# A change to a kernel

A Trainium2 kernel in raw Bass. Each change is traced through the code before it is run; then its result is given, and at the end why.

## The inputs

From the reference program:

~~~python
D_MODEL = 1024
BATCH = 1
SEQ = 256
DEPTH = 2
N_A = DEPTH // 2
N_B = DEPTH - N_A
CONV_W = 3
N_HEADS = 8
HEAD_DIM = D_MODEL // N_HEADS
BLOCK = 256
TOPK = 3
Q_CHUNK = 32
ROT_DIM = HEAD_DIM // 4
ROPE_THETA = 500000.0
MEM_LEN = 256
MEM_HEADS = 4
MEM_HEAD_DIM = D_MODEL // MEM_HEADS
D_FF = ((8 * D_MODEL + 3 * 256 - 1) // (3 * 256)) * 256
EPS = 1e-6
DEPTH_2 = 1
DN_HEADS = 8
DN_HEAD_DIM = 128
DN_WIDTH = DN_HEADS * DN_HEAD_DIM
CONV_K = 5
CHUNK = 64
MLA_HEADS = 8
Q_LORA = 512
KV_LORA = 256
NOPE_DIM = 128
ROPE_DIM = 64
V_DIM = 128
QK_DIM = NOPE_DIM + ROPE_DIM
MLA_WIDTH = MLA_HEADS * V_DIM
ROPE_THETA_2 = 10000.0
Q_BLOCK = 128
N_EXPERTS = 16
CAPACITY_FACTOR = 2
D_EXPERT = 1024
N_BRANCHES = 2
N_MOD = 6
IN_SPLITS = (3 * DN_WIDTH,
             DN_WIDTH,
             2 * DN_HEADS,
             2 * DN_HEADS,
             Q_LORA,
             KV_LORA,
             ROPE_DIM,
             N_BRANCHES * D_MODEL)
N_IN = sum(IN_SPLITS)
def setup_inputs(seed=0):
    out = dict(first_inputs(seed))
    for name, value in second_inputs(seed + 1).items():
        if name != "x":
            out[name + "_2"] = value
    return out
def setup_inputs(seed=0):
    import zlib
    import numpy as np
    out = dict(_drawn_inputs(seed))
    spreads = {}
    factors = {'norm_mem': 8.0,
     'norm_memkv': 8.0,
     'norm_ffn': 3.278,
     'norm_final': 2.714,
     'kv_norm': 8.0,
     'b_mod_2': 4.165,
     'g_mix_2': 5.612,
     'a_log_2': 2.745,
     'dn_o_gain_2': 8.0,
     'q_gain_2': 8.0,
     'w_uq_2': 3.131,
     'kv_gain_2': 8.0,
     'g_ffn_2': 5.005}
    for name, (base, spread) in spreads.items():
        noise = np.random.default_rng([zlib.crc32(name.encode()), seed]).standard_normal(out[name].shape)
        drawn = base * np.exp(spread * noise) if base else spread * noise
        out[name] = __import__('jax').numpy.asarray(drawn.astype(out[name].dtype))
    for name, factor in factors.items():
        out[name] = (out[name] * factor).astype(out[name].dtype)
    return out
~~~

## The kernel

This version passes the check below. Parts that the changes do not touch are left out, as marked.

~~~python
import math
import concourse.bass as bass
import numpy as np
from concourse import mybir
ALU = mybir.AluOpType
ACT = mybir.ActivationFunctionType
F32 = mybir.dt.float32
F32R = mybir.dt.float32r
I32 = mybir.dt.int32
AX_X = mybir.AxisListType.X
P = 128
EPS = 1e-6
RING = 4
# ... lines 14 to 17 left out
SEQ = 256
D = 1024
KT = D // P
TT = SEQ // P
D_FF = 2816
FT = D_FF // P
ROT = 32
# ... lines 25 to 29 left out
ROPE_2 = 64
# ... lines 31 to 42 left out
    def do(self, fn, *after):
        self.n += 1
        def run(e):
            for sem, value in after:
                e.wait_ge(sem, value)
            fn(e).then_inc(self.sem, 1)
        self.ops.append(run)
        return (self.sem, self.n)
# ... lines 51 to 54 left out
        self.e, self.sem, self.base, self.k = e, sem, base, 0
# ... lines 56 to 59 left out
    def link_but_one(self, ins, last=False):
# ... lines 61 to 64 left out
def build(nc, A, out):
    sbuf_at = {}
    top = [0]
    def place(name, shape, dt, offset=None):
        size = 4 * int(np.prod(shape[1:]))
        if offset is None:
            offset = top[0]
            top[0] += (size + 31) // 32 * 32
        sbuf_at[name] = offset
        return nc.alloc_sbuf_tensor_at(name, list(shape), dt, offset=BASE + offset)
    BASE = (nc.sbuf_base + 63) // 64 * 64
    S = {n: nc.alloc_semaphore(n) for n in (
# ... lines 77 to 79 left out
    raw_in = [nc.alloc_semaphore(f"raw_in{s}") for s in range(RING)]
# ... lines 81 to 86 left out
    G = bank[:4]
    X = bank[4:]
    raw = [place(f"w_raw{s}", [P, CHUNK_W], F32) for s in range(RING)]
    whi = [place(f"w_hi{s}", [P, CHUNK_W], F32R) for s in range(RING)]
    wlo = [place(f"w_lo{s}", [P, CHUNK_W], F32R, offset=sbuf_at[f"w_raw{s}"]) for s in range(RING)]
    side = [place(f"w_mod{s}", [P, 2, D], F32) for s in range(RING)]
    ident = place("ident", [P, P], F32)
    ones = place("ones", [P, P], F32)
    vcol = place("vcol", [P, 256], F32)
    small = place("small", [P, 192], F32)
# ... lines 97 to 112 stand in the diff
        evac_a = 4
        evac_v = 4
        tiles = None
        bank = 0
    st = Stream()
    def all_used():
        return (S["chunk_used"], RING + st.n)
    def act_evacs():
        return (S["act_evac"], st.evac_a)
# ... lines 122 to 124 left out
    def finish(rows_done):
        stored = nc.alloc_semaphore("stored")
        waits = [all_used(), dve_evacs(), act_evacs(), (S["pool_done"], pool.n)]
# ... lines 128 to 153 left out
    def halves(parts):
        if len(parts) == 2:
            return parts
# ... lines 157 to 163 stand in the diff
        def run(e):
# ... lines 165 to 172 left out
            if beside:
                for c in range(n):
                    one(c, c % RING)
            else:
                loop(e, n, one)
# ... lines 178 to 183 stand in the diff
    def lo_split(e, m, slot):
        e.wait_ge(S["hi_ready"], m + 1)
        e.wait_ge(S["chunk_used"], m + 1)
        w = width_of(m)
        e.tensor_tensor(wlo[slot][:, 0:w], raw[slot][:, 0:w], whi[slot][:, 0:w].bitcast(F32),
# ... lines 189 to 192 left out
    def gemm(n, source, pe_chunk, act_chunk=None, dve_chunk=None, ready=(), act_ready=(),
             dve_ready=(), follow=AHEAD, act_links=0, dve_links=0, banks_of=None, width=CHUNK_W,
             bank0=None, beside=None):
        base = st.n
# ... lines 197 to 201 left out
        st.bank = (b0 + n) % RING
        by_dve = dve_chunk is not None and banks_of != "act"
        evac, e0 = (S["dve_evac"], ev) if by_dve else (S["act_evac"], ea)
        free = [list(bank_free[(b0 + c) % RING]) for c in range(RING)]
        for c in range(max(0, n - RING), n):
            bank_free[(b0 + c) % RING] = [(evac, e0 + c + 1)]
        def run_pe(e):
            for sem, value in ready:
# ... lines 210 to 232 left out
        def runner(split, chunk, waits, sem, evbase, links, chain):
            def run(e):
                def one(c, u):
                    splits(e, c, u, split)
                    if chunk is not None:
# ... lines 238 to 242 left out
                        chunk(e, c, (u + b0) % RING, ch).then_inc(sem, 1)
# ... lines 244 to 260 left out
    def chunk_in_parts(source, parts, bk=None, act_chunk=None, dve_chunk=None, act_ready=(), dve_ready=(), dve_links=0, by_dve=False, split_at=0):
        base, ea, ev, slot = st.n, st.evac_a, st.evac_v, st.n % RING
# ... lines 263 to 267 left out
        st.bank = (bk + 1) % RING
        free = list(bank_free[bk])
# ... lines 270 to 283 left out
        def run_act(e):
# ... lines 285 to 287 left out
            act_chunk(e, 0, bk, None).then_inc(S["act_evac"], 1)
# ... lines 289 to 312 left out
    def cols(W, width=256, first=0):
        K = W.shape[0]
        v = W.rearrange("(k p) n -> p k n", p=P)
        k = K // P
        def source(c, slot):
            return [(slot[:, 0:k * width].rearrange("p (k n) -> p k n", k=k),
                     v[:, :, bass.ds(c * width + first, width)])]
        return source
    def fm_chunk(bh, bl, width=256, kts=KT):
        def chunk(e, c, u, slot):
            for f in range(width // P):
                dst = G[u][:, f * SEQ:(f + 1) * SEQ]
                for k in range(kts):
                    if f == 0:
                        wait_tile(e, k)
                    lo, hi_ = k * width + f * P, k * width + (f + 1) * P
                    e.matmul(dst, whi[slot][:, lo:hi_], bh[:, k, :], start=(k == 0), stop=False)
                    e.matmul(dst, whi[slot][:, lo:hi_], bl[:, k, :], start=False, stop=False)
                    ins = e.matmul(dst, wlo[slot][:, lo:hi_], bh[:, k, :], start=False,
                                   stop=(k == kts - 1))
            return ins
        return chunk
    def tm_chunk(bh, bl, width=256, kts=KT):
        def chunk(e, c, u, slot):
            for t in range(TT):
                dst = G[u][:, t * width:(t + 1) * width]
                for k in range(kts):
                    if t == 0:
                        wait_tile(e, k)
                    xs = slice(t * P, (t + 1) * P)
                    w0, w1 = whi[slot][:, k * width:(k + 1) * width], wlo[slot][:, k * width:(k + 1) * width]
                    e.matmul(dst, bh[:, k, xs], w0, start=(k == 0), stop=False)
                    e.matmul(dst, bh[:, k, xs], w1, start=False, stop=False)
                    ins = e.matmul(dst, bl[:, k, xs], w0, start=False, stop=(k == kts - 1))
            return ins
# ... lines 348 to 369 left out
    def tm_pairs(bh, bl, pairs, width=256):
# ... lines 371 to 380 left out
    def copy_fm(dst):
        flat = dst.rearrange("p k t -> p (k t)")
        return lambda e, c, u, ch: e.activation(flat[:, bass.ds(c * BANK, BANK)], G[u][:, :], ACT.Copy)
    def copy_tm(dst, width=256, first=0):
# ... lines 385 to 387 left out
    def add_tm(dst, width=256):
        def chunk(e, c, u, ch):
            d = dst[:, :, bass.ds(c * width, width)]
            return e.tensor_tensor(d, d, G[u][:, :].rearrange("p (t n) -> p t n", t=TT), ALU.add)
# ... lines 392 to 396 left out
    for n_, k_ in VROWS:
# ... lines 398 to 404 left out
    misc = nc.alloc_semaphore("vectors_in")
# ... lines 406 to 415 stand in the diff
    act.raw(lambda e: e.dma_start(vrow[0:16, 0, :], A["norm_mix"].rearrange("a (k p) -> (a k) p", p=P)).then_inc(mix_in, 16))
    def load_vectors(e):
        for n_, k_ in VROWS[1:]:
# ... lines 419 to 424 left out
        for j, v_ in enumerate((A["b_mod_2"][:, 3 * D:4 * D], A["b_mod_2"][:, 4 * D:5 * D], A["g_ffn_2"])):
# ... lines 426 to 449 stand in the diff
    act.do(lambda e: e.activation(small[:, 160:161], neg_half[:, 0:1], ACT.Square), t_nh)
    for n_ in range(4):
        dve.raw(lambda e, n_=n_: e.memset(small[:, 179 + n_:180 + n_], 0.0).then_inc(S["act_evac"], 1))
        dve.raw(lambda e, n_=n_: e.memset(small[:, 168 + n_:169 + n_], 0.0).then_inc(S["dve_evac"], 1))
        dve.raw(lambda e, n_=n_: e.memset(small[:, 172 + n_:173 + n_], 0.0).then_inc(S["lo_ready"], 1))
    xfree = {0: None, 1: None, 2: None, 3: None}
# ... lines 456 to 458 left out
    def rstd_rows(src, ready, width, half=None, by_act=False):
# ... lines 460 to 462 left out
        a_ = dve.do(lambda e: e.tensor_tensor_reduce(
            out=xn[:, 0, 0:width], in0=src[:, 0, :], in1=src[:, 0, :], scale=1.0, scalar=0.0,
            op0=ALU.mult, op1=ALU.add, accum_out=ss[:, 0:1]), *ready)
# ... lines 466 to 478 left out
    def norm_rows(src, ready, half=None, by_act=False):
        rs, t = rstd_rows(src, ready, D, half, by_act)
        t0 = dve.do(lambda e: e.tensor_scalar(xn[:, 0, :], src[:, 0, :], rs[:, 0:1], None, ALU.mult), t)
# ... lines 482 to 496 left out
    def split_features(toks, gain, bias, free, also=(), into=None, behind=None, whole=None):
# ... lines 498 to 530 left out
    def norm_to_features(src, ready, gain, bias, free, vector=None, whole=None):
# ... lines 532 to 535 left out
        return split_features(turn_rows(xn, rows), gain, bias, free, whole=whole)
    def attention(heads, kts, scale, score, v, pbuf, ptbuf, ready, causal=None, free=(), vector=None, beside=None):
# ... lines 538 to 607 left out
        tp = softmax(0, ts)
# ... lines 609 to 625 left out
        xfree[0] = xfree[1] = t_soft[heads - 1]
        return tl
    xn_rope = place("xn_rope", [P, KT, SEQ], F32, offset=sbuf_at["xn"])
# ... lines 629 to 632 left out
    pb0 = place("pb0", [P, TT, SEQ], F32, offset=F0 + 32832)
    pb1 = place("pb1", [P, TT, SEQ], F32, offset=F0 + 34880)
    ptb = place("ptb", [P, 2, SEQ], F32, offset=F0 + 38976)
# ... lines 636 to 652 left out
    mod_used = nc.alloc_semaphore("mod_used")
    side_in = [nc.alloc_semaphore(f"mod_in{s}") for s in range(RING)]
# ... lines 655 to 658 left out
        n_ = MOD_ORDER.index(v_)
        def load(e):
            if n_:
                e.wait_ge(mod_used, 4 * (n_ - 1) + j + 1)
            e.dma_start(side[j][:, :, :], A["w_mod_2"][0].rearrange("(k p) n -> p k n", p=P)
                        [:, 2 * j:2 * j + 2, v_ * D:(v_ + 1) * D]).then_inc(side_in[j], 16)
        return load
    def modulate(v_, j):
        n_ = MOD_ORDER.index(v_)
        free = list(bank_free[3]) + [t_cw] if j == 0 else []
# ... lines 669 to 687 left out
    mem_in = nc.alloc_semaphore("mem_in")
# ... lines 689 to 691 left out
    for t_ in range(TT):
# ... lines 693 to 701 left out
    th = split_features(turned, lambda k: col("norm_mix", k), None, [t_gain])
# ... lines 703 to 720 left out
    gemm(4, cols(W), fm_chunk(h_hi, h_lo), act_chunk=copy_bc(0), ready=[th])
# ... lines 722 to 727 left out
    pairs = vpair[:, :].rearrange("r (p h) -> r h p", h=2)
# ... lines 729 to 733 left out
    for j, dst in enumerate((bpair[:, 0:8], bpair[:, 8:16], xgain)):
        dve.do(lambda e, j=j, dst=dst: e.tensor_copy(dst.rearrange("p (c h) -> p c h", h=2), by_pair[:, j, :, :]))
# ... lines 736 to 739 left out
    gemm(4, cols(W, first=D), fm_chunk(h_hi, h_lo), act_chunk=copy_bc(4))
    t_bc = act_evacs()
    def conv_chunk(e, c, u, ch):
        k0 = 2 * c
# ... lines 744 to 764 left out
    gemm(4, cols(W, first=2 * D), fm_chunk(h_hi, h_lo), dve_chunk=conv_chunk, dve_links=9,
         dve_ready=[t_bc, t_z0, t_vcol])
    t_conv_out = dve_evacs()
# ... lines 768 to 774 stand in the diff
    def mem_attention(l, features, into, key, vector):
        W = A["mem_w_kv"][l]
# ... lines 777 to 780 left out
        else:
            gemm(1, cols(W, first=D + 512), tm_chunk(*features), act_chunk=copy_tm(vv, first=512), act_ready=[x_ready],
                 beside={0: mod_load(4, 0)})
# ... lines 784 to 794 left out
        to = attention(4, 2, 256 ** -0.5, score, vv, (pb0, pb1), ptb, [act_evacs(), dve_evacs()], free=[all_used()],
                       vector=vector)
# ... lines 797 to 818 left out
        gemm(FT, source, fm_chunk(h_hi, h_lo), act_chunk=act_silu, dve_chunk=dve_gate, dve_links=2,
             ready=[tx], act_ready=[tx], dve_ready=[tx])
# ... lines 821 to 837 left out
    down_bank = nc.alloc_semaphore("down_bank")
# ... lines 839 to 842 left out
        free = [list(w) for w in bank_free]
        all_gated = dve_evacs()
        def chunk(e, c, u, slot):
            if c == 1:
                e.wait_ge(*all_gated)
            last = c == n - 1
            for kb in ([(kk, b) for b in DOWN_BANKS for kk in range(2)] if last else
                       [(kk, b) for kk in range(2) for b in DOWN_BANKS]):
                kk, b = kb
                if c == 0 and kk == 0:
                    for w in free[b]:
                        e.wait_ge(*w)
                k = 2 * c + kk
                for t_ in (b // 2,):
                    for hf in (b % 2,):
                        dst = G[2 * t_ + hf][:, :]
                        w0 = whi[slot][:, kk * D + hf * BANK:kk * D + (hf + 1) * BANK]
                        w1 = wlo[slot][:, kk * D + hf * BANK:kk * D + (hf + 1) * BANK]
                        xh, xl = a_hi[:, k, t_ * P:(t_ + 1) * P], a_lo[:, k, t_ * P:(t_ + 1) * P]
                        e.matmul(dst, xh, w0, start=(k == 0), stop=False)
                        e.matmul(dst, xh, w1, start=False, stop=False)
                        ins = e.matmul(dst, xl, w0, start=False, stop=(k == 2 * n - 1))
                if last and kk == 1 and b != DOWN_BANKS[-1]:
                    ins.then_inc(down_bank, 1)
            return ins
# ... lines 868 to 871 left out
    def gemm_straight(n, source, chunk, beside, held=0):
        base = st.n
        load_chunks(n, source, base, beside)
        def run_pe(e):
            for c in range(n):
                e.wait_ge(S["hi_ready"], base + c + 1)
                e.wait_ge(S["lo_ready"], RING + base + c + 1)
                chunk(e, c, c % RING, (base + c) % RING).then_inc(S["chunk_used"], 1)
# ... lines 880 to 887 left out
    def rope_fm(buf, tiles, tab, swap, rows, ready, tmp, first=0, between=None):
        n = (tiles + 1) // 2
        f = buf[0:rows, :, :].rearrange("p k t -> p (k t)")
        tf = tmp[0:rows, :, :].rearrange("p k t -> p (k t)")
        for j in range(n):
            kk = min(2, tiles - 2 * j)
            b = (first + j) % 4
            w = list(ready) + ([xfree[b]] if xfree[b] else [])
            cs = slice(j * BANK, j * BANK + kk * SEQ)
            tp = pe.do(lambda e, b=b, cs=cs, kk=kk: e.matmul(X[b][0:rows, 0:kk * SEQ], swap[:, :], f[:, cs],
                                                             start=True, stop=True), *w, t_swap)
            td = dve.do(lambda e, b=b, cs=cs, kk=kk: e.tensor_tensor(
                tf[:, cs].rearrange("p (k t) -> p k t", k=kk),
                X[b][0:rows, 0:kk * SEQ].rearrange("p (k t) -> p k t", k=kk),
                tab[:, 1:2, :].broadcast_to((rows, kk, SEQ)), ALU.mult), tp, t_rope, *ready)
            xfree[b] = td
            if between and j in between:
                between[j]()
        b3 = buf[0:rows, 0:tiles, :]
        t = dve.do(lambda e: e.tensor_tensor(b3, b3, tab[:, 0:1, :].broadcast_to((rows, tiles, SEQ)), ALU.mult), td, tp)
        return dve.do(lambda e: e.tensor_tensor(b3, b3, tmp[0:rows, 0:tiles, :], ALU.add), t)
    mem_attention(0, h2, (h_hi, h_lo), lambda k: kT[:, k, :], 1)
    tx, tx1, _ = ffn(0)
# ... lines 911 to 914 left out
    th = split_features(turned, lambda k: col("kv_norm", k), None, [all_used()])
# ... lines 916 to 923 left out
    for _ in v_first:
# ... lines 925 to 930 left out
    t_q = act_evacs()
# ... lines 932 to 941 left out
    for _ in k_first:
        pass
    for _ in keys2_part(1):
        pass
    def memory_parts():
        yield from keys2_part(2, bk=1)
        yield from keys2_part(3, bk=2)
        yield from values2_part(0, bk=0)
        yield from values2_part(1, bk=1)
# ... lines 951 to 953 left out
    to = attention(8, 1, 128 ** -0.5, score1, vv, (pb0, pb1), ptb, [t_q, t1, t_causal],
                   causal=causal, free=[all_used()], vector=0, beside={h: lambda: next(memory_side) for h in range(8)})
    gemm(4, cols(A["moba_w_o"][0]), tm_chunk(a_hi, a_lo), dve_chunk=add_tm(x), ready=[to])
    mem_attention(1, (h_hi, h_lo), h2, lambda k: keys2[k // 6][:, k % 6, :], 4)
    A0 = sbuf_at["a_hi"]
# ... lines 959 to 964 left out
    dtb = place("dtb", [P, 2, 16], F32, offset=KEEP + 128)
# ... lines 966 to 968 left out
    gt_in, gfin_in = nc.alloc_semaphore("gt_in"), nc.alloc_semaphore("gfin_in")
    def load_late(e):
        for w in mem_done:
            e.wait_ge(*w)
        for j, v_ in enumerate((2, 5)):
            e.dma_start(gtb[:, j, :], A["b_mod_2"][:, v_ * D:(v_ + 1) * D].broadcast_to((P, D))).then_inc(gt_in, 16)
        e.dma_start(gfin[:, :], A["norm_final"].rearrange("(a d) -> a d", a=1).broadcast_to((P, D))).then_inc(gfin_in, 16)
        for j, nm in enumerate(("a_log_2", "dt_bias_2")):
            e.dma_start(dtb[:, j, :], A[nm].rearrange("a b c -> a (b c)").broadcast_to((P, 16))).then_inc(gfin_in, 16)
    act.raw(load_late)
    def modulation_prepare():
        after = [all_used(), dve_evacs()]
        row = t_mod["row"]
        t0 = dve.do(lambda e: e.memset(mexp[:, :], 0.0), *after)
# ... lines 983 to 1010 left out
        xfree[0] = t
# ... lines 1012 to 1038 left out
    C_Z, C_B, C_CQ, C_CKV, C_KR, C_G = 3072, 4096, 4128, 4640, 4896, 4960
# ... lines 1040 to 1043 left out
    t_roots = pool.do(lambda e: e.tensor_tensor(roots[:, 2:4], vq[:, 2:4], neg_half[:, 0:2], ALU.pow), t, t_nh)
    t_root1 = pool.do(lambda e: e.tensor_tensor(roots[:, 0:2], vq[:, 0:2], neg_half[:, 0:2], ALU.pow), t_roots)
    t0 = dve.do(lambda e: e.tensor_scalar(nrow[:, 0, :], xn[:, 0, :], roots[:, 2:3], None, ALU.mult), t_roots)
    t1 = act.do(lambda e: e.activation(nrow[:, 1, :], xn[:, 1, :], ACT.Copy, scale=roots[:, 3:4]), t_roots)
    turned = turn_rows(nrow, [t0, t1])
    th = split_features(turned, lambda k: mcol[:, 1, k:k + 1], lambda k: mcol[:, 0, k:k + 1], [all_used()], also=[tcol])
    dve.raw(lambda e, m=st.n + AHEAD - 1: lo_split(e, m, m % RING))
    for t_ in range(TT):
        t_x0 = dve.do(lambda e, t_=t_: e.tensor_scalar(x[:, t_, :], xn[:, t_, :], roots[:, t_:t_ + 1], None, ALU.mult), t_root1, th)
    Win = A["w_in_2"][0]
    S0 = sbuf_at["w_mod0"]
    qn = place("qn", [P, 8, SEQ], F32, offset=F0 + 8192)
    kn = place("kn", [P, 8, SEQ], F32, offset=F0 + 16384)
# ... lines 1057 to 1064 stand in the diff
    ga = place("ga", [P, TT, D], F32, offset=S0 + 8256)
    zs = place("zs", [P, TT, D], F32, offset=S0 + 20544)
# ... lines 1067 to 1093 left out
    blk = place("blk", [P, P], F32, offset=KEEP + 1056)
# ... lines 1095 to 1102 left out
    conv_silu = nc.alloc_semaphore("conv_silu")
    class Conv:
# ... lines 1105 to 1117 left out
        def chunk(self, c, in_parts=False):
            if c == 0:
                for b in range(2):
                    for o_ in (0, SEQ + 2):
                        self.tz = dve.do(lambda e, b=b, o_=o_: e.memset(pad[:, b, :, o_:o_ + 2], 0.0), *self.free)
            self.padded[c] = (S["act_evac"], st.evac_a + 1)
            self.turned[c] = (S["dve_evac"], st.evac_v + 1)
            if c:
                Conv.silus += 1
                self.silu[c - 1] = (conv_silu, Conv.silus)
            def act_pad(e, c_, u, ch):
                if c:
                    self.silu_of(e, c - 1)
                if c >= 2:
                    e.wait_ge(*self.turned[c - 2])
                return e.activation(pad[:, c % 2, :, 2:2 + SEQ], G[u][:, :].rearrange("p (k t) -> p k t", k=2), ACT.Copy)
            def dve_conv(e, c_, u, ch):
                e.wait_ge(*self.padded[c])
                if c >= 2:
                    e.wait_ge(*self.silu[c - 2])
                for w in range(CONV2):
                    for f in range(2):
                        k = (c // 2) * 8 + self.h0 + (c % 2) * 2 + f
                        y = cy[:, c % 2, f, :]
                        src = pad[:, c % 2, f, w:w + SEQ]
                        ins = (e.tensor_scalar(y, src, w5col(w, k), None, ALU.mult) if w == 0 else
                               e.scalar_tensor_tensor(out=y, in0=src, scalar=w5col(w, k), in1=y, op0=ALU.mult, op1=ALU.add))
                        if (w, f) != (CONV2 - 1, 1):
                            ch.link_but_one(ins, last=(w == CONV2 - 1))
                return ins
            if in_parts:
                return chunk_in_parts(self.source(c), [fm_part(h_hi, h_lo, f) for f in range(2)], act_chunk=act_pad,
                                      dve_chunk=dve_conv, dve_links=9, dve_ready=[self.tz])
            gemm(1, self.source(c), fm_chunk(h_hi, h_lo), act_chunk=act_pad, dve_chunk=dve_conv, dve_links=9, banks_of="act",
                 act_ready=[self.tz, *self.free] if c == 0 else [], dve_ready=[self.tz])
# ... lines 1153 to 1157 left out
    def z_part(c, bk=None, pieces=2):
        return chunk_in_parts(cols(Win, first=C_Z + c * 256), [tm_part(h_hi, h_lo, t_, ks_) for t_ in range(TT) for ks_ in np.array_split(range(KT), pieces // 2)],
                              act_chunk=lambda e, c_, u, ch: e.activation(
# ... lines 1161 to 1198 stand in the diff
        t3 = dve.do(lambda e, j=j: e.reciprocal(rl[:, j, :], rl[:, j, :]), t3)
        for k in range(k0, k1):
            g_ = col("q_gain_2", k) if j == 0 else col("kv_gain_2", k - 4)
            t4 = dve.do(lambda e, j=j, k=k, g_=g_: e.scalar_tensor_tensor(
# ... lines 1203 to 1231 stand in the diff
            dst = G[u][:, hh * SEQ:(hh + 1) * SEQ]
            for k in range(2):
                a_ = k * BANK + hh * 256
                w0, w1 = whi[slot][:, a_:a_ + P], wlo[slot][:, a_:a_ + P]
                e.matmul(dst, w0, a_hi[:, 12 + k, :], start=(k == 0), stop=False)
                e.matmul(dst, w0, a_lo[:, 12 + k, :], start=False, stop=False)
                e.matmul(dst, w1, a_hi[:, 12 + k, :], start=False, stop=(k == 1))
        for t_ in range(TT):
            for hh in range(2):
                dst = X[(c + 2) % 4][:, t_ * 256 + hh * P:t_ * 256 + (hh + 1) * P]
                for k in range(2):
                    a_ = k * BANK + hh * 256 + P
                    w0, w1 = whi[slot][:, a_:a_ + P], wlo[slot][:, a_:a_ + P]
                    xs = slice(t_ * P, (t_ + 1) * P)
# ... lines 1246 to 1249 left out
    def ukv_evac(e, c, u, ch):
        e.activation(kn[:, 2 * c:2 * c + 2, :], G[u][:, :].rearrange("p (h t) -> p h t", h=2), ACT.Copy)
        return e.activation(vm[:, :, c * 256:(c + 1) * 256], X[(c + 2) % 4][:, :].rearrange("p (t n) -> p t n", t=TT), ACT.Copy)
    ea_kv = st.evac_a
    gemm(4, cols(A["w_ukv_2"][0], width=512), ukv_chunk, act_chunk=ukv_evac, width=2 * BANK)
    t_ukv = act_evacs()
    for b in range(4):
# ... lines 1257 to 1263 stand in the diff
    conv[0].chunk(2)
    def pool_last():
        return (S["pool_done"], pool.n)
    OUT = 30000.0
    t = pool.do(lambda e: e.memset(blk[:, :], 0.0), t_rope2)
    pool.do(lambda e: e.memset(tri[:, :, :], 0.0))
    pool.do(lambda e: e.memset(hal[:, :, :], 0.0))
    pool.do(lambda e: e.memset(id64[:, :], 0.0))
    pool.do(lambda e: e.memset(msk[:, 0:2, :, :], 0.0))
    pool.do(lambda e: e.memset(msk[:, 2, :, :], 1.0))
    t = pool.do(lambda e: e.memset(lev[:, :, :], 1.0))
    for b in range(2):
        cs = slice(64 * b, 64 * b + 64)
        pool.do(lambda e, b=b, cs=cs: e.memset(blk[cs, cs], 1.0), t)
        pool.do(lambda e, b=b, cs=cs: e.memset(hal[cs, b, :], 1.0), t)
        t2 = pool.do(lambda e, b=b, cs=cs: e.memset(tri[cs, :, cs], 1.0), t)
        pool.do(lambda e, cs=cs: e.affine_select(out=id64[cs, :], in_=id64[cs, :], compare_op=ALU.not_equal,
                                                 fill=1.0, base=0, pattern=[[-1, CH]], channel_multiplier=1), t2)
        pool.do(lambda e, cs=cs: e.affine_select(out=tri[cs, 0, cs], in_=tri[cs, 0, cs], compare_op=ALU.is_ge,
                                                 fill=0.0, base=0, pattern=[[1, CH]], channel_multiplier=-1), t2)
        pool.do(lambda e, cs=cs: e.affine_select(out=tri[cs, 1, cs], in_=tri[cs, 1, cs], compare_op=ALU.is_ge,
                                                 fill=0.0, base=0, pattern=[[-1, CH]], channel_multiplier=1), t2)
        for m_, d_, sgn, op in ((0, 0, -1, ALU.is_gt), (0, 1, 1, ALU.is_gt), (1, 0, 1, ALU.is_ge),
                                (1, 1, -1, ALU.is_ge), (2, 0, 1, ALU.is_gt), (2, 1, -1, ALU.is_gt)):
# ... lines 1288 to 1290 left out
        for d_ in range(2):
# ... lines 1292 to 1296 left out
        for l in range(6):
# ... lines 1298 to 1302 left out
            t3 = pool.do(lambda e, v_=v_, sz=sz: e.affine_select(
                out=v_, in_=v_, compare_op=ALU.is_ge, fill=0.0, base=sz - 1,
                pattern=[[sz, CH // sz], [0, sz]], channel_multiplier=-1), t3)
    for l in range(5, -1, -1):
        lower = lev[:, l - 1, :] if l else id64[:, :]
        t3 = pool.do(lambda e, l=l, lower=lower: e.tensor_tensor(lev[:, l, :], lev[:, l, :], lower, ALU.subtract), t3)
    t_masks = t3
    steps = gb[:, 6:8, :, :].rearrange("p a t s -> p (a t s)").rearrange("p (g s h) -> p g s h", g=2, s=4)
    def place_of(d_, step):
        c = step if d_ == 0 else 3 - step
        return c // 2, c % 2, slice(64 * (c % 2), 64 * (c % 2) + 64), slice(c * 64, c * 64 + 64)
# ... lines 1314 to 1321 stand in the diff
        t1 = act.do(lambda e: e.activation(s2, s2, ACT.Exp), t1)
        t2 = act.do(lambda e: e.activation(dtb[:, 0, :], dtb[:, 0, :], ACT.Exp), (gfin_in, 48))
        t0 = dve.do(lambda e: e.tensor_scalar(beta, beta, 1.0, None, ALU.add), t0)
        gate_t["beta"] = dve.do(lambda e: e.reciprocal(beta, beta), t0)
# ... lines 1326 to 1328 left out
        t1 = dve.do(lambda e: e.scalar_tensor_tensor(out=s1, in0=s1, scalar=0.0, in1=s2, op0=ALU.max, op1=ALU.add), t1, t)
        t1 = dve.do(lambda e: e.scalar_tensor_tensor(out=gg, in0=s1, scalar=-1.0, in1=dtb[:, 0:1, :].broadcast_to((P, TT, 16)),
# ... lines 1331 to 1334 left out
        for t_ in range(TT):
# ... lines 1336 to 1368 left out
    class Group:
# ... lines 1370 to 1572 left out
        def recur(self, bk, bfree, *free):
# ... lines 1574 to 1581 left out
            for step in range(4):
# ... lines 1583 to 1649 left out
                else:
                    t3 = dve.do(lambda e, dst=dst: e.tensor_tensor(dst, dst, w3(1), ALU.add), tin, t_o)
# ... lines 1652 to 1658 left out
                yield
            for b in range(3):
# ... lines 1661 to 1670 stand in the diff
        if h < 7:
# ... lines 1672 to 1684 stand in the diff
            dst[:, :, first + c * 256:first + (c + 1) * 256], G[u][:, :].rearrange("p (t n) -> p t n", t=TT), func)
    def gate_chunk(dst, col0, func, c, *free):
        gemm(1, cols(Win, first=col0 + c * 256), tm_chunk(h_hi, h_lo), act_chunk=sig_tm(dst, func, c * 256), act_ready=list(free))
# ... lines 1688 to 1693 left out
    def mla_out(c):
        def chunk(e, c_, u, ch):
            cs = slice(c * 256, (c + 1) * 256)
            return e.tensor_tensor(merged[:, :, cs], G[u][:, :].rearrange("p (t n) -> p t n", t=TT), gat[:, :, cs], ALU.mult)
# ... lines 1698 to 1891 left out
        def chunk(e, c_, u, ch):
            if c:
                e.wait_ge(S["dve_evac"], ev_m + c)
            cs = slice(c * 256, (c + 1) * 256)
            ch.link(e.tensor_tensor(mt[:, c % 2, :, :], G[u][:, :].rearrange("p (t n) -> p t n", t=TT), ga[:, :, cs], ALU.mult))
            return e.tensor_tensor(merged[:, :, cs], merged[:, :, cs], mt[:, c % 2, :, :], ALU.add)
# ... lines 1898 to 1984 left out
        def chunk(e, c_, u, ch):
            if c:
                e.wait_ge(S["dve_evac"], ev_r + c)
            cs = slice(c * 256, (c + 1) * 256)
            ch.link(e.tensor_tensor(mt[:, c % 2, :, :], G[u][:, :].rearrange("p (t n) -> p t n", t=TT),
                                    gt[:, 0:1, cs].broadcast_to((P, TT, 256)), ALU.mult))
            return e.tensor_tensor(x[:, :, cs], x[:, :, cs], mt[:, c % 2, :, :], ALU.add)
# ... lines 1992 to 2146 left out
    def sp_experts(e):
        for n_ in range(7, NCH):
            if n_ == 7:
                e.wait_ge(*t_merged)
            elif 9 <= n_ < 17:
                e.wait_ge(S["chunk_used"], RING + first - 4 + (n_ - 9) // 2 + 1)
# ... lines 2153 to 2228 left out
    g2_in = nc.alloc_semaphore("g_final_in")
    def load_g2(e):
        for w in done_before:
            e.wait_ge(*w)
        e.dma_start(gf2[:, :], A["g_final_2"].rearrange("(a d) -> a d", a=1).broadcast_to((P, D))).then_inc(g2_in, 16)
    act.raw(load_g2)
    def act_experts(e):
# ... lines 2236 to 2242 left out
        def hidden_T(x_):
# ... lines 2244 to 2246 left out
            e.activation(hT[x_ % 2][:, :, :], XT[:, 0:W4].rearrange("p (c q) -> p c q", c=2), ACT.Copy).then_inc(e_hT, 1)
# ... lines 2248 to 2295 left out
    rows_done = [[act.do(lambda e, t_=t_: e.activation(x[:, t_, 0:BANK], x[:, t_, 0:BANK], ACT.Copy, scale=rstd[:, t_:t_ + 1]),
                         inv_rms[t_], gained_rows[t_, 0])] for t_ in range(TT)]
    rows_done[0].append(dve.do(lambda e: e.tensor_scalar(x[:, 0, c1], x[:, 0, c1], rstd[:, 0:1], None, ALU.mult), inv_rms[0], gained_rows[0, 1]))
    rows_done[1].append(dve.do(lambda e: e.scalar_tensor_tensor(out=x[:, 1, c1], in0=G[3][:, :], scalar=rstd[:, 1:2], in1=gf2[:, c1],
# ... lines 2300 to 2310 stand in the diff
    from concourse.bass_utils import run_bass_kernel_spmd
    nc = bacc.Bacc("TRN2", target_bir_lowering=False, num_devices=1, dynamic_dma_scratch_size=1024)
    arrays, A = {}, {}
    for name, value in list(inputs.items()) + list(constants().items()):
        a = np.ascontiguousarray(value)
        arrays[f"in_{name}_dram"] = a
        A[name] = nc.dram_tensor(f"in_{name}_dram", a.shape, mybir.dt.from_np(a.dtype), kind="ExternalInput").ap()
# ... lines 2318 to 2321 left out
~~~

## The check

Each version is built for the chip and then run in the instruction-level simulator with its race detector on. The run must end, and the outputs must be finite and agree with the reference within bounds. A version can fail by a data race, a semaphore race, a deadlock, NaN or inf, wrong values, a read of memory that it has not written, or a refusal by the build. The simulator fills memory that was never written with NaN and refuses most reads of bytes that still belong to an earlier tile. The race detector takes semaphore waits and drains, with what follows from them, as order. Queue order serves between TensorE's matmuls and transposes, except in the row-tile case below; on another engine it does not order a compute instruction's write after an earlier compute instruction's read, whatever the distance. It also counts as data races, when nothing orders them, two engines on one PSUM bank and 32-partition quadrant, reads included; two matmuls from different row tiles of one tiling mode into one bank and quadrant; and two Pool instructions in which different Q7 cores both read or both write the same 16 partitions, the cores being counted from each operand's start partition. A wait on an engine's compute instruction covers its earlier compute instructions. Most reads of SBUF or PSUM bytes last written under another tensor's name are refused, padding included.

## Change 1, to the kernel above

~~~diff
--- before.py
+++ after.py
@@ -97,16 +97,15 @@
     neg_half = place("neg_half", [P, 4], F32)
     eps = place("eps", [P, 4], F32)
     swap1 = place("swap1", [ROT, ROT], F32)
-    swap2 = place("swap2", [ROPE_2, ROPE_2], F32)
     rope1 = place("rope1", [ROT, 2, SEQ], F32)
-    rope2 = place("rope2", [ROPE_2, 2, SEQ], F32)
+    rope2 = place("rope2", [P, 2, SEQ], F32)
     x = place("x", [P, TT, D], F32)
     h_hi = place("h_hi", [P, KT, SEQ], F32R)
     h_lo = place("h_lo", [P, KT, SEQ], F32R)
     xn = place("xn", [P, TT, D], F32)
     a_hi = place("a_hi", [P, FT, SEQ], F32R)
     a_lo = place("a_lo", [P, FT, SEQ], F32R)
-    invf = place("invf", [ROPE_2, 2], F32)
+    invf = place("invf", [P, 2], F32)
     F0 = top[0]
     class Stream:
         n = 0
@@ -157,7 +156,7 @@
         (dst, src), = parts
         h = dst.shape[1] // 2
         return [(dst[:, 0:h, :], src[:, 0:h, :]), (dst[:, h:2 * h, :], src[:, h:2 * h, :])]
-    narrow = {}
+    narrow, also_in = {}, {}
     def width_of(m):
         return narrow.get(m, CHUNK_W) if isinstance(m, int) else CHUNK_W
     def load_chunks(n, source, base, beside=None):
@@ -178,6 +177,8 @@
         sp.raw(run)
     def hi_split(e, m, slot):
         e.wait_ge(raw_in[slot], (m - slot) * (LANDED // RING) + LANDED)
+        if isinstance(m, int) and m in also_in:
+            e.wait_ge(*also_in[m])
         e.wait_ge(S["chunk_used"], m + 1)
         w = width_of(m)
         e.activation(whi[slot][:, 0:w], raw[slot][:, 0:w], ACT.Copy).then_inc(S["hi_ready"], 1)
@@ -406,10 +407,10 @@
     mix_in = nc.alloc_semaphore("first_gain_in")
     x_in = nc.alloc_semaphore("x_in")
     pos_in = nc.alloc_semaphore("positions_in")
-    ang = place("ang", [ROPE_2, 4, SEQ], F32, offset=sbuf_at["a_hi"] + 16384)
-    pos_f = place("pos_f", [ROPE_2, 2, SEQ], F32, offset=sbuf_at["a_hi"] + 20480)
-    angles = place("angles", [ROPE_2, 4, SEQ], F32, offset=sbuf_at["a_lo"] + 16384)
-    pos_i = place("pos_i", [ROPE_2, 2, SEQ], I32, offset=sbuf_at["a_lo"] + 20480)
+    ang = place("ang", [P, 4, SEQ], F32, offset=sbuf_at["a_hi"] + 16384)
+    pos_f = place("pos_f", [P, 2, SEQ], F32, offset=sbuf_at["a_hi"] + 20480)
+    angles = place("angles", [P, 4, SEQ], F32, offset=sbuf_at["a_lo"] + 16384)
+    pos_i = place("pos_i", [P, 2, SEQ], I32, offset=sbuf_at["a_lo"] + 20480)
     def load_x(e):
         e.dma_start(x[:, :, :], A["x"][0].rearrange("(t p) d -> p t d", p=P)).then_inc(x_in, 16)
     act.raw(load_x)
@@ -426,24 +427,23 @@
             e.dma_start(vpair[4 * j:4 * j + 4, :], v_.rearrange("a (c n) -> (a c) n", c=4)).then_inc(misc, 16)
         e.dma_start(invf[:, :], A["inv_freq"]).then_inc(pos_in, 16)
         for j, nm in enumerate(("positions", "positions_2")):
-            e.dma_start(pos_i[:, j, :], A[nm].broadcast_to((ROPE_2, SEQ))).then_inc(pos_in, 16)
+            e.dma_start(pos_i[:, j, :], A[nm].broadcast_to((P, SEQ))).then_inc(pos_in, 16)
     MISC = (misc, 16 * (len(VROWS) + 4))
     t_ones = pool.do(lambda e: e.memset(ones[:, :], 1.0))
     t_nh = pool.do(lambda e: e.memset(neg_half[:, :], -0.5))
     t = pool.do(lambda e: e.memset(eps[:, :], EPS))
     t_eps = pool.do(lambda e: e.memset(eps[:, 0:1], 128 * EPS), t)
     pool.do(lambda e: e.memset(ident[:, :], 0.0))
-    pool.do(lambda e: e.memset(swap1[:, :], 0.0))
-    t = pool.do(lambda e: e.memset(swap2[:, :], 0.0))
+    t = pool.do(lambda e: e.memset(swap1[:, :], 0.0))
     t_id = pool.do(lambda e: e.affine_select(out=ident[:, :], in_=ident[:, :], compare_op=ALU.not_equal,
                                              fill=1.0, base=0, pattern=[[-1, P]], channel_multiplier=1), t)
-    for sw, n_ in ((swap1, ROT), (swap2, ROPE_2)):
-        t = pool.do(lambda e, sw=sw, n_=n_: e.affine_select(
-            out=sw[:, :], in_=sw[:, :], compare_op=ALU.not_equal, fill=-1.0, base=-(n_ // 2),
-            pattern=[[-1, n_]], channel_multiplier=1), t)
-        t = pool.do(lambda e, sw=sw, n_=n_: e.affine_select(
-            out=sw[:, :], in_=sw[:, :], compare_op=ALU.not_equal, fill=1.0, base=n_ // 2,
-            pattern=[[-1, n_]], channel_multiplier=1), t)
+    def half_swap(sw, n_, t):
+        for fill, base in ((-1.0, -(n_ // 2)), (1.0, n_ // 2)):
+            t = pool.do(lambda e, fill=fill, base=base: e.affine_select(
+                out=sw, in_=sw, compare_op=ALU.not_equal, fill=fill, base=base,
+                pattern=[[-1, n_]], channel_multiplier=1), t)
+        return t
+    t = half_swap(swap1[:, :], ROT, t_id)
     t_swap = t
     for n_ in range(4):
         dve.raw(lambda e, n_=n_: e.memset(small[:, 164 + n_:165 + n_], 0.0).then_inc(S["chunk_used"], 1))
@@ -768,7 +768,7 @@
     tiles_of[t_conv_out] = [(S["dve_evac"], ev0 + k // 2 + 1) for k in range(KT)]
     gemm(4, cols(A["mem_w_kv"][0]), fm_chunk(*h2), act_chunk=copy_fm(kT), ready=[t_memkv], act_ready=[t_conv_out],
          beside={j: mod_load(1, j) for j in range(4)})
-    for j, (tab, n_) in enumerate(((rope1, ROT), (rope2, ROPE_2))):
+    for j, (tab, n_) in enumerate(((rope1, ROT), (rope2, P))):
         for q in range(2):
             t_rope = act.do(lambda e, j=j, q=q, tab=tab, n_=n_: e.activation(tab[:, q, :], angles[0:n_, 2 * j + q, :], ACT.Sin), t_ang)
     gemm(4, cols(A["conv_w_out"][0]), tm_chunk(a_hi, a_lo), dve_chunk=add_tm(x), ready=[t_conv_out])
@@ -1057,8 +1057,14 @@
     vm = place("vm", [P, TT, D], F32, offset=F0 + 24576)
     AU = 14 * SEQ * 4
     lat = place("lat", [P, 6, SEQ], F32, offset=A0 + AU)
-    krr = place("krr", [ROPE_2, 1, SEQ], F32, offset=A0 + AU + 6144)
-    qr = place("qr", [ROPE_2, 8, SEQ], F32, offset=sbuf_at["a_lo"] + AU)
+    B0 = sbuf_at["a_lo"] + AU
+    krr = place("krr", [P, SEQ], F32, offset=A0 + AU + 6144)
+    krt = place("krt", [P, SEQ], F32, offset=A0 + AU + 7168)
+    krz = [place(f"krz{b}", [P, SEQ], F32, offset=A0 + AU + 1024 * b) for b in range(2)]
+    qr = place("qr", [P, 4, SEQ], F32, offset=B0)
+    krab = place("krab", [96, SEQ], F32, offset=B0 + 4096)
+    krT = place("krT", [P, TT, 2, ROPE_2], F32, offset=B0 + 5120)
+    swap2 = place("swap2", [P, P], F32, offset=B0 + 6144)
     ab = place("ab", [P, TT, 32], F32, offset=KEEP + 288)
     merged = place("merged", [P, TT, D], F32, offset=F0 + 8192)
     gat = place("gat", [P, TT, D], F32, offset=F0 + 16384)
@@ -1161,38 +1167,46 @@
                                   zs[:, :, c * 256:(c + 1) * 256], G[u][:, :].rearrange("p (t n) -> p t n", t=TT),
                                   ACT.Copy if c < 2 else ACT.Silu),
                               act_ready=[mod_done], bk=bk)
-    gemm(3, cols(Win, first=C_CQ), fm_chunk(h_hi, h_lo), act_chunk=copy_fm(lat[:, :, :]), ready=[th], act_ready=[th])
     sq = place("sq", [P, 6, SEQ], F32, offset=XN)
     rl = place("rl", [P, 2, SEQ], F32, offset=XN + 6144)
-    t = act.do(lambda e: e.activation(sq[:, :, :], lat[:, :, :], ACT.Square), act_evacs(), th, t_x0)
+    def lat_evac(e, c, u, ch):
+        x3 = G[u][:, :].rearrange("p (k t) -> p k t", k=2)
+        e.activation(lat[:, 2 * c:2 * c + 2, :], x3, ACT.Copy)
+        return e.activation(sq[:, 2 * c:2 * c + 2, :], x3, ACT.Square)
+    t = pool.do(lambda e: e.memset(swap2[:, :], 0.0), th)
+    for b in range(2):
+        cs = slice(64 * b, 64 * b + 64)
+        t_swap2 = half_swap(swap2[cs, cs], ROPE_2, t)
+    gemm(3, cols(Win, first=C_CQ), fm_chunk(h_hi, h_lo), act_chunk=lat_evac, ready=[th], act_ready=[th, t_x0])
+    t = act_evacs()
     def kr_source(c, slot):
         v = Win.rearrange("(k p) n -> p k n", p=P)
         dst = slot[:, 0:KT * 96].rearrange("p (k n) -> p k n", k=KT)
         return [(dst[:, :, 0:64], v[:, :, C_KR:C_KR + 64]), (dst[:, :, 64:96], v[:, :, C_B:C_B + 32])]
     def kr_chunk(e, c, u, slot):
         for k in range(KT):
-            w0, w1 = whi[slot][:, k * 96:k * 96 + 64], wlo[slot][:, k * 96:k * 96 + 64]
-            e.matmul(G[u][0:64, 0:SEQ], w0, h_hi[:, k, :], start=(k == 0), stop=False)
-            e.matmul(G[u][0:64, 0:SEQ], w0, h_lo[:, k, :], start=False, stop=False)
-            e.matmul(G[u][0:64, 0:SEQ], w1, h_hi[:, k, :], start=False, stop=(k == KT - 1))
-        for t_ in range(TT):
-            for k in range(KT):
-                w0, w1 = whi[slot][:, k * 96 + 64:k * 96 + 96], wlo[slot][:, k * 96 + 64:k * 96 + 96]
-                xs = slice(t_ * P, (t_ + 1) * P)
-                d_ = G[u][:, SEQ + t_ * 32:SEQ + t_ * 32 + 32]
-                e.matmul(d_, h_hi[:, k, xs], w0, start=(k == 0), stop=False)
-                e.matmul(d_, h_hi[:, k, xs], w1, start=False, stop=False)
-                ins = e.matmul(d_, h_lo[:, k, xs], w0, start=False, stop=(k == KT - 1))
+            w0, w1 = whi[slot][:, k * 96:k * 96 + 96], wlo[slot][:, k * 96:k * 96 + 96]
+            e.matmul(G[u][0:96, 0:SEQ], w0, h_hi[:, k, :], start=(k == 0), stop=False)
+            e.matmul(G[u][0:96, 0:SEQ], w0, h_lo[:, k, :], start=False, stop=False)
+            ins = e.matmul(G[u][0:96, 0:SEQ], w1, h_hi[:, k, :], start=False, stop=(k == KT - 1))
         return ins
     def kr_evac(e, c, u, ch):
-        e.activation(krr[:, 0, :], G[u][0:64, 0:SEQ], ACT.Copy)
-        return e.activation(ab[:, :, :], G[u][:, SEQ:SEQ + 64].rearrange("p (t n) -> p t n", t=TT), ACT.Copy)
+        return e.activation(krab[:, :], G[u][0:96, 0:SEQ], ACT.Copy)
     gemm(1, kr_source, kr_chunk, act_chunk=kr_evac, width=KT * 96)
-    t_lat = act_evacs()
+    t_krab = act_evacs()
+    sums_done = {}
     for j, (k0, k1) in enumerate(((0, 4), (4, 6))):
         for k in range(k0, k1):
-            tp = pe.do(lambda e, j=j, k=k, k0=k0, k1=k1: e.matmul(X[j][:, 0:SEQ], ones[:, :], sq[:, k, :],
-                                                                  start=(k == k0), stop=(k == k1 - 1)), t, xfree[j])
+            sums_done[j] = pe.do(lambda e, j=j, k=k, k0=k0, k1=k1: e.matmul(X[j][:, 0:SEQ], ones[:, :], sq[:, k, :],
+                                                                            start=(k == k0), stop=(k == k1 - 1)), t, xfree[j])
+    for t_ in range(TT):
+        tp = pe.do(lambda e, t_=t_: e.transpose(X[2][:, t_ * 96:t_ * 96 + 96], krab[:, t_ * P:(t_ + 1) * P], ident[0:96, 0:96]),
+                   t_krab, xfree[2])
+    x3 = X[2][:, 0:TT * 96].rearrange("p (t n) -> p t n", t=TT)
+    t_krT = act.do(lambda e: e.activation(krT[:, :, :, :], x3[:, :, 0:64].rearrange("p t (a n) -> p t a n", a=1).broadcast_to((P, TT, 2, ROPE_2)), ACT.Copy), tp)
+    t_ab = xfree[2] = act.do(lambda e: e.activation(ab[:, :, :], x3[:, :, 64:96], ACT.Copy), tp)
+    for j, (k0, k1) in enumerate(((0, 4), (4, 6))):
+        tp = sums_done[j]
         t2 = dve.do(lambda e, j=j, n_=(k1 - k0) * P: e.tensor_scalar(rl[:, j, :], X[j][:, 0:SEQ], 1.0 / n_, EPS, ALU.mult, ALU.add), tp, th)
         xfree[j] = t2
         t3 = act.do(lambda e, j=j: e.activation(rl[:, j, :], rl[:, j, :], ACT.Sqrt), t2)
@@ -1203,29 +1217,45 @@
                 out=lat[:, k, :], in0=lat[:, k, :], scalar=g_, in1=rl[:, j, :], op0=ALU.mult, op1=ALU.mult), t3)
     t5 = act.do(lambda e: e.activation(a_hi[:, 8:14, :], lat[:, :, :], ACT.Copy), t4)
     t_l = dve.do(lambda e: e.tensor_tensor(a_lo[:, 8:14, :], lat[:, :, :], a_hi[:, 8:14, :].bitcast(F32), ALU.subtract), t5)
-    krt = place("krt", [ROPE_2, 1, SEQ], F32, offset=A0 + AU + 7168)
-    rope_fm(krr, 1, rope2, swap2, ROPE_2, [t_lat], krt, first=2)
     conv = [Conv(0, mod_done), None]
-    for c in range(2):
-        conv[0].chunk(c)
+    conv[0].chunk(0)
+    for t_ in range(TT):
+        tp = pe.do(lambda e, t_=t_: e.transpose(X[3][:, t_ * P:(t_ + 1) * P], krT[:, t_, :, :].rearrange("p a n -> p (a n)"), ident[:, :]),
+                   t_krT, xfree[3])
+    t_krr = xfree[3] = act.do(lambda e: e.activation(krr[:, :], X[3][:, 0:SEQ], ACT.Copy), tp)
+    conv[0].chunk(1)
     def uq_chunk(e, c, u, slot):
         e.wait_ge(*(xfree_at[c] if c < 2 else (S["act_evac"], ea_uq + c - 1)))
-        for hh in range(2):
-            for (m, o, dst) in ((P, 0, G[u][:, hh * SEQ:(hh + 1) * SEQ]),
-                                (64, P, X[c % 2][0:64, hh * SEQ:(hh + 1) * SEQ])):
-                for k in range(4):
-                    a_ = k * 384 + hh * 192 + o
-                    w0, w1 = whi[slot][:, a_:a_ + m], wlo[slot][:, a_:a_ + m]
-                    e.matmul(dst, w0, a_hi[:, 8 + k, :], start=(k == 0), stop=False)
-                    e.matmul(dst, w0, a_lo[:, 8 + k, :], start=False, stop=False)
-                    ins = e.matmul(dst, w1, a_hi[:, 8 + k, :], start=False, stop=(k == 3))
+        w_hi, w_lo = (w[slot][:, 0:4 * 384].rearrange("p (k n) -> p k n", k=4) for w in (whi, wlo))
+        pairs = [(G[u][:, hh * SEQ:(hh + 1) * SEQ], lambda w, k, hh=hh: w[:, k, 2 * P * hh:2 * P * hh + P]) for hh in range(2)]
+        pairs.append((X[c % 2][:, 0:SEQ], lambda w, k: w[:, k, P:2 * P]))
+        for dst, of in pairs:
+            for k in range(4):
+                e.matmul(dst, of(w_hi, k), a_hi[:, 8 + k, :], start=(k == 0), stop=False)
+                e.matmul(dst, of(w_hi, k), a_lo[:, 8 + k, :], start=False, stop=False)
+                ins = e.matmul(dst, of(w_lo, k), a_hi[:, 8 + k, :], start=False, stop=(k == 3))
         return ins
     def uq_evac(e, c, u, ch):
         e.activation(qn[:, 2 * c:2 * c + 2, :], G[u][:, :].rearrange("p (h t) -> p h t", h=2), ACT.Copy)
-        return e.activation(qr[:, 2 * c:2 * c + 2, :], X[c % 2][0:64, :].rearrange("p (h t) -> p h t", h=2), ACT.Copy)
+        return e.activation(qr[:, c, :], X[c % 2][:, 0:SEQ], ACT.Copy)
     xfree_at = dict(xfree)
     ea_uq = st.evac_a
-    gemm(4, cols(A["w_uq_2"][0], width=384), uq_chunk, act_chunk=uq_evac, ready=[t_l], act_ready=[t_l], width=4 * 384)
+    rotated_in = nc.alloc_semaphore("rotated_in")
+    def uq_views(c, slot):
+        v = A["w_uq_2"][0].rearrange("(k p) n -> p k n", p=P)[:, :, c * 384:(c + 1) * 384]
+        return slot[:, 0:4 * 384].rearrange("p (k n) -> p k n", k=4), v
+    def uq_source(c, slot):
+        dst, v = uq_views(c, slot)
+        return [(dst[:, :, 0:192], v[:, :, 0:192]), (dst[:, :, 256:384], v[:, :, 192:320])]
+    def uq_rotated(c):
+        def load(e):
+            dst, v = uq_views(c, raw[(uq0 + c) % RING])
+            e.dma_start(dst[:, :, 192:256], v[:, :, 320:384]).then_inc(rotated_in, 16)
+        return load
+    uq0 = st.n
+    also_in.update({uq0 + c: (rotated_in, 16 * (c + 1)) for c in range(4)})
+    gemm(4, uq_source, uq_chunk, act_chunk=uq_evac, ready=[t_l], act_ready=[t_l], width=4 * 384,
+         beside={c: uq_rotated(c) for c in range(4)})
     def ukv_chunk(e, c, u, slot):
         e.wait_ge(*(xfree_at[2 + c] if c < 2 else (S["act_evac"], ea_kv)))
         for hh in range(2):
@@ -1257,7 +1287,15 @@
         xfree[b] = t_ukv
     z_side = z_part(0)
     next(z_side)
-    t_q = rope_fm(qr, 8, rope2, swap2, ROPE_2, [t_ukv], xn_rope, between={1: lambda: next(z_side)})
+    t_kz = pool.do(lambda e: e.memset(krz[0][64:128, :], 0.0), t_l)
+    t_kz = pool.do(lambda e: e.memset(krz[1][0:64, :], 0.0), t_l)
+    tp = pe.do(lambda e: e.matmul(X[2][:, 0:SEQ], swap2[:, :], krr[:, :], start=True, stop=True), t_krr, t_swap2, xfree[2])
+    td = xfree[2] = dve.do(lambda e: e.tensor_tensor(krt[:, :], X[2][:, 0:SEQ], rope2[:, 1, :], ALU.mult), tp, t_rope)
+    t = dve.do(lambda e: e.tensor_tensor(krr[:, :], krr[:, :], rope2[:, 0, :], ALU.mult), td)
+    for b in range(2):
+        cs = slice(64 * b, 64 * b + 64)
+        dve.do(lambda e, b=b, cs=cs: e.tensor_tensor(krz[b][cs, :], krr[cs, :], krt[cs, :], ALU.add), t, t_l)
+    t_q = rope_fm(qr, 4, rope2, swap2, P, [t_ukv, t_swap2], xn_rope)
     t_rope2 = t_q
     for _ in z_side:
         pass
@@ -1314,8 +1352,8 @@
     beta, gg, gc, eg, be, ek, s1, s2 = (gb[:, j, :, :] for j in range(8))
     gate_t = {}
     def gates():
-        t0 = act.do(lambda e: e.activation(beta, ab[:, :, 0:16], ACT.Exp, scale=-1.0), t_lat, t_rope2)
-        t = dve.do(lambda e: e.tensor_tensor(s1, ab[:, :, 16:32], dtb[:, 1:2, :].broadcast_to((P, TT, 16)), ALU.add), t_lat, t_rope2, (gfin_in, 48))
+        t0 = act.do(lambda e: e.activation(beta, ab[:, :, 0:16], ACT.Exp, scale=-1.0), t_ab, t_rope2)
+        t = dve.do(lambda e: e.tensor_tensor(s1, ab[:, :, 16:32], dtb[:, 1:2, :].broadcast_to((P, TT, 16)), ALU.add), t_ab, t_rope2, (gfin_in, 48))
         t1 = dve.do(lambda e: e.tensor_scalar(s2, s1, -1.0, None, ALU.mult), t)
         t1 = dve.do(lambda e: e.tensor_tensor(s2, s2, s1, ALU.min), t1)
         yield
@@ -1661,10 +1699,13 @@
                 bfree[b] = [t3]
             self.done = [*o_done, t3, (S["pe_done"], pe.n)]
     def beside_heads():
+        yield from conv[0].chunk(3, in_parts=True)
         yield from conv[0].chunk(4, in_parts=True)
         yield from conv[0].chunk(5, in_parts=True)
-        yield from z_part(1)
     heads_side = beside_heads()
+    def z_second():
+        for _ in z_part(1):
+            pass
     group = [Group(0), Group(1)]
     gates_side, unit_side = gates(), group[0].unit(lambda: [(st.bank + j) % RING for j in range(4)], t_rope2)
     def beside_head(h):
@@ -1672,13 +1713,13 @@
             next(heads_side)
         if h in (1, 2, 4, 5, 6, 7):
             next(gates_side)
-        if h in (3, 4, 5, 6):
+        if h in (4, 5, 6, 7):
             next(unit_side)
     def score2(e, h, t_, dst):
         e.matmul(dst, qn[:, h, t_ * P:(t_ + 1) * P], kn[:, h, :], start=True, stop=False)
-        return e.matmul(dst, qr[:, h, t_ * P:(t_ + 1) * P], krr[:, 0, :], start=False, stop=True)
-    to = attention(8, 1, 192 ** -0.5, score2, vm, (pb0, pb1), ptb, [t_ukv, t_rope2], free=[all_used()],
-                   beside={"first": lambda: conv[0].chunk(3), **{h: lambda h=h: beside_head(h) for h in range(1, 8)}})
+        return e.matmul(dst, qr[:, h // 2, t_ * P:(t_ + 1) * P], krz[h % 2][:, :], start=False, stop=True)
+    to = attention(8, 1, 192 ** -0.5, score2, vm, (pb0, pb1), ptb, [t_ukv, t_rope2, t_kz], free=[all_used()],
+                   beside={"first": z_second, **{h: lambda h=h: beside_head(h) for h in range(1, 8)}})
     conv[0].last_silu()
     def sig_tm(dst, func, first=0):
         return lambda e, c, u, ch: e.activation(
@@ -2300,11 +2341,11 @@
                                                                 op0=ALU.mult, op1=ALU.mult), inv_rms[1], (g2_in, 16)))
     return finish(rows_done)
 def constants():
-    inv = np.zeros((ROPE_2, 2), np.float32)
+    inv = np.zeros((P, 2), np.float32)
     f1 = np.float32(THETA_1) ** (-np.arange(0, ROT, 2, dtype=np.float32) / np.float32(ROT))
     f2 = np.float32(THETA_2) ** (-np.arange(ROPE_2 // 2, dtype=np.float32) / np.float32(ROPE_2 // 2))
-    inv[:, 0] = np.tile(f1, 4)
-    inv[:, 1] = np.tile(f2, 2)
+    inv[:, 0] = np.tile(f1, 8)
+    inv[:, 1] = np.tile(f2, 4)
     return {"inv_freq": inv}
 def kernel(**inputs):
     import concourse.bacc as bacc
~~~

### Trace

1. Hunks in order, no judgement.
- Placements: `swap2` leaves the fixed area; `rope2`, `invf` become [P, ...].
- `also_in`: `hi_split` gains an extra wait for listed chunks.
- `ang`, `pos_f`, `angles`, `pos_i` become 128 rows; the positions broadcast to P rows.
- Pool setup: `half_swap` builds `swap1` only.
- The Sin pass fills `rope2` over P rows.
- New `krr`, `krt`, `krz`, `qr`, `krab`, `krT`, `swap2` in the tails of `a_hi` and `a_lo`.
- `lat_evac` writes `lat` and `sq`; `swap2` is built on Pool; kr chunk becomes one 96-row product; transposes into X[2] follow.
- Second transposes into X[3]; conv chunks 0 and 1 sit around them; uq is repacked with a third DMA on `rotated_in`.
- `krz` filled by Pool and DVE; q rotation over 4 tiles.
- `gates` waits `t_ab`; attention side work is reordered; `score2` uses `krz`.
- `constants`: 128-row frequencies.

2. Space in the tails. `a_lo` holds 22*1024 = 22528 bytes and AU = 14336. `qr` takes 4096, `krab` 1024 at +4096, `krT` 2*2*64*4 = 1024 at +5120, `swap2` 512 at +6144, ending at 20992. In `a_hi`, `krt` ends at 14336+8192 = 22528. Both fit. The fixed area trades 512 bytes of `swap2` away; `rope2` and `invf` keep their bytes per partition.

3. Angles: `np.tile(f1, 8)` has 16*8 = 128 rows, `np.tile(f2, 4)` has 32*4 = 128 rows. Both match `inv` (P, 2), and rows 64-127 repeat rows 0-63, as two stacked heads need.

4. Pool setup. The `swap1` memset is now `t`, and the `ident` select waits for it. `half_swap(..., t_id)` chains both selects. The `swap2` memset waits for `th`, whose split waited on `all_used()`, so the last matmul reads of the `a_lo` tail are done. Its selects cover blocks (0:64, 0:64) and (64:128, 64:128), each waiting for the memset; the off-diagonal zeros come from that memset. `t_swap2` is the last of them and covers the first block. The later `t = act_evacs()` overwrites `t` harmlessly, since each wait was captured in its call.

5. `lat_evac`. ACT writes `sq` over XN. The last readers of `xn` are the `nrow` copies, row 0 on DVE and row 1 on ACT (covered through `turned` and `th`), and the DVE row writes (`t_x0`). `act_ready=[th, t_x0]` names both. Could the earlier wait on `t_x0` lock against the DVE `lo_split` ahead of it? That split needs `hi_ready` for chunk st.n+AHEAD-1, apparently from the previous group's run-ahead; the splits' lines are left out, so this stays open at low weight.

6. kr. The product has M = 96 on G[u][0:96, 0:SEQ], 24 matmuls in one group. `krab` is [96, 256]; each transpose reads [96, 128] with a 96x96 identity and gives [128, 96]. Columns 0:96 and 96:192 of X[2] are disjoint and nothing accumulates there. `t_krT` and `t_ab` wait for the second transpose, and PE completes in order. `krT` doubles the 64 columns, so the X[3] transposes give kr in rows 0-63 and again in 64-127. `t_krr` guards X[3]. The layout is right.

7. uq packing. `uq_source` places source 0:192 at 0:192 and 192:320 at 256:384; `uq_rotated` places 320:384 at 192:256. Columns P:2P are then rope of head 2c followed by rope of head 2c+1. The nope slices 0:128 and 256:384 also match. All 384 columns are written, so the split reads no unwritten column.

8. Does the split wait properly for the third DMA? Chunk uq0+c waits `(rotated_in, 16 * (c + 1))`. All four loads do `.then_inc(rotated_in, 16)` on one semaphore. Trip c = 0: the wait is for 16. Load 1 goes into another ring slot. The slots are `(uq0 + c) % RING` with RING = 4, so the four chunks use four different slots, and freeing slot 1 depends on chunk uq0-3, not on chunk uq0 landing or being split. Load 1 can therefore be issued while load 0 is in flight. The exact SP waits of lines 165 to 172 are left out, but a ring that loads ahead of the split likely does not make each load wait for the one before.

9. Consequence of step 8. The Trainium skill's DMA page states that a DMA posts its +16 as independent increments from up to 16 engines, that completion is not FIFO per issuing engine, and that two DMAs in flight on one semaphore can let a "16·(k+1)" wait pass early. Eight increments of load 0 plus eight of load 1 meet the wait at 16 while part of load 0 is missing. Trips c = 1 (32) and c = 2 (48) have the same hole; c = 3 (64) is the full total and is sound. Does the `raw_in[slot]` wait close it? It counts only the two main parts of that slot. The contrast with other code is plain: `raw_in` and `side_in` are one per slot, and `MISC` and `(gfin_in, 48)` wait for totals. No line orders rotated load c+1 after the wait for c.

10. `krz`. The bytes overlap `lat` tiles 0 and 1. `lat` was last read by `t_l` (DVE) and `t5` (ACT, which `t_l` waits for); the Pool memsets and the DVE adds wait for `t_l`. Halves: `krz[0]` has rows 64-127 from Pool and 0-63 from DVE, and `krz[1]` the reverse. Scores wait for `t_kz`, which covers both memsets. Head h reads `qr[:, h // 2]` against `krz[h % 2]`, and the zero half cancels the other head. The DVE adds precede `t_rope2` on DVE, so that wait covers them.

11. Pool neighbours of those memsets. `memset(krz[0][64:128, :])` starts at 64, so core 0 writes partitions 64-79. The next full-height Pool write, `memset(blk[:, :])`, has core 4 writing 64-79 and waits only for `t_rope2`. No DVE or PE step up to `t_rope2` waits for `t_kz`, so no printed wait orders these two. If the core rule applies whatever the bytes, this is a possible second report, and it comes later than step 9's wait.

12. `rope_fm(qr, 4, ...)`: n = 2, banks X[0] and X[1], both freed by `t_ukv`. K rotation uses X[2] and waits for `xfree[2]`. `swap2` was completed under `t_swap2`. `heads_side` now carries three in-parts chunks, stepped under `if h < 7`.

13. Weighing. The arithmetic and layout hold throughout. The first fault met is `rotated_in`: the wait for chunk uq0 at 16 can be satisfied by different DMAs' increments, and nothing orders them. The Pool core overlap ranks second and is later. The forecast is a semaphore race at the first uq split.

Verdict before the run: it fails with a semaphore race (chance of passing: 14 in 100).

### Result

The version failed with a semaphore race.

~~~text
SemaphoreRace: Activation (I-13668) waits for semaphore $132 rotated_in >= 16, which can be met by SP (I-18793) (incremented it to 16) and also by SP (I-18801) (incremented it to 48): on hardware the wait may pass after either.
~~~

## Why change 1 failed

Another version passed the same check. Against the failing version:

~~~diff
--- before.py
+++ after.py
@@ -1240,7 +1240,7 @@
         return e.activation(qr[:, c, :], X[c % 2][:, 0:SEQ], ACT.Copy)
     xfree_at = dict(xfree)
     ea_uq = st.evac_a
-    rotated_in = nc.alloc_semaphore("rotated_in")
+    rotated_in = [nc.alloc_semaphore(f"rotated_in{c}") for c in range(4)]
     def uq_views(c, slot):
         v = A["w_uq_2"][0].rearrange("(k p) n -> p k n", p=P)[:, :, c * 384:(c + 1) * 384]
         return slot[:, 0:4 * 384].rearrange("p (k n) -> p k n", k=4), v
@@ -1250,10 +1250,10 @@
     def uq_rotated(c):
         def load(e):
             dst, v = uq_views(c, raw[(uq0 + c) % RING])
-            e.dma_start(dst[:, :, 192:256], v[:, :, 320:384]).then_inc(rotated_in, 16)
+            e.dma_start(dst[:, :, 192:256], v[:, :, 320:384]).then_inc(rotated_in[c], 16)
         return load
     uq0 = st.n
-    also_in.update({uq0 + c: (rotated_in, 16 * (c + 1)) for c in range(4)})
+    also_in.update({uq0 + c: (rotated_in[c], 16) for c in range(4)})
     gemm(4, uq_source, uq_chunk, act_chunk=uq_evac, ready=[t_l], act_ready=[t_l], width=4 * 384,
          beside={c: uq_rotated(c) for c in range(4)})
     def ukv_chunk(e, c, u, slot):
@@ -1288,7 +1288,7 @@
     z_side = z_part(0)
     next(z_side)
     t_kz = pool.do(lambda e: e.memset(krz[0][64:128, :], 0.0), t_l)
-    t_kz = pool.do(lambda e: e.memset(krz[1][0:64, :], 0.0), t_l)
+    t_kz = pool.do(lambda e: e.memset(krz[1][0:64, :], 0.0), t_kz)
     tp = pe.do(lambda e: e.matmul(X[2][:, 0:SEQ], swap2[:, :], krr[:, :], start=True, stop=True), t_krr, t_swap2, xfree[2])
     td = xfree[2] = dve.do(lambda e: e.tensor_tensor(krt[:, :], X[2][:, 0:SEQ], rope2[:, 1, :], ALU.mult), tp, t_rope)
     t = dve.do(lambda e: e.tensor_tensor(krr[:, :], krr[:, :], rope2[:, 0, :], ALU.mult), td)
@@ -1303,7 +1303,7 @@
     def pool_last():
         return (S["pool_done"], pool.n)
     OUT = 30000.0
-    t = pool.do(lambda e: e.memset(blk[:, :], 0.0), t_rope2)
+    t = pool.do(lambda e: e.memset(blk[:, :], 0.0), t_rope2, t_kz)
     pool.do(lambda e: e.memset(tri[:, :, :], 0.0))
     pool.do(lambda e: e.memset(hal[:, :, :], 0.0))
     pool.do(lambda e: e.memset(id64[:, :], 0.0))
@@ -1713,7 +1713,7 @@
             next(heads_side)
         if h in (1, 2, 4, 5, 6, 7):
             next(gates_side)
-        if h in (4, 5, 6, 7):
+        for _ in range({4: 1, 6: 1, 7: 2}.get(h, 0)):
             next(unit_side)
     def score2(e, h, t_, dst):
         e.matmul(dst, qn[:, h, t_ * P:(t_ + 1) * P], kn[:, h, :], start=True, stop=False)
~~~

The message reports `rotated_in`. All four extra loads of `uq_rotated` do `.then_inc(rotated_in, 16)` on one semaphore, while `hi_split` for chunk uq0+c waits for `16 * (c + 1)`. The four chunks use four different raw slots, so SP can issue later loads before the first has landed. The wait for 16 can then be filled by increments of other loads. The message names this: the Activation wait for 16 can be met by the SP DMA that brought the count to 16 and by the one that brought it to 48. The later waits for 32 and 48 are likely exposed too; only 64 is the full total.

The deciding rule is in the Trainium skill's DMA page and in the message: engines of one DMA finish independently, and a count on a shared semaphore short of the total proves nothing about an earlier load while a later one that is not ordered after it may be in flight.

The repair allocates `rotated_in[c]` for each chunk, increments that one, and waits for 16 on it. Each wait then needs exactly its own DMA's full count, so this is a cure. A chip would be harmed as well: `hi_split` could copy columns 192:256 while part still holds the slot's older contents. The DMA page records stale data from this pattern on trn2; this kernel was not run on one.

The trace in hindsight. Steps 8 and 9 decided it. Step 2 has a false count: "trades 512 bytes of `swap2` away". The removed `[ROPE_2, ROPE_2]` F32 tile took 64 * 4 = 256 bytes per partition; nothing depended on it. Step 5's doubt about a lock is settled for the simulator, as the passing version keeps that order. Step 9's reading of `raw_in` and step 8's of the SP loop rest partly on left-out lines; the message bears out the overlap. Step 12's stepping of `heads_side` rested on the condition `if h < 7` in `beside_head`. Step 11's Pool overlap was not reported; by the check's core rule it stands in the printed code, since cores 0 and 4 both write partitions 64-79. The passing version does not have it: the `blk` memset there also waits for `t_kz`.

To carry over. When an extra DMA per chunk is added beside a ring of loads, check whether the next one is ordered after the previous one's wait or after its landing. If it is ordered after neither, a running count on one semaphore is unsound short of the total; each load in flight that is waited for by itself then needs its own semaphore.
